# A change to a kernel

A Trainium2 kernel in Tile. Each change is traced through the code before it is run; then its result is given, and at the end why.

## The inputs

From the reference program:

~~~python
D_MODEL = 1024
BATCH = 1
SEQ = 256
DEPTH = 2
GRID_W = 64
CTX_LEN = 256
N_EVEN = (DEPTH + 1) // 2
N_ODD = DEPTH // 2
MLA_HEADS = 8
QK_NOPE_DIM = 64
QK_ROPE_DIM = 32
QK_HEAD_DIM = QK_NOPE_DIM + QK_ROPE_DIM
V_HEAD_DIM = 64
Q_LORA_RANK = 384
KV_LORA_RANK = 256
QK_SCALE = QK_HEAD_DIM ** -0.5
ROPE_BASE = 10000.0
BLOCK_Q = 128
CONV_GROUPS = 8
CONV_GROUP_DIM = 64
CONV_DIM = CONV_GROUPS * CONV_GROUP_DIM
CONV_WIDTH = 3
CONV_OFFSET = Q_LORA_RANK + KV_LORA_RANK + QK_ROPE_DIM
IN_PROJ_DIM = CONV_OFFSET + 3 * CONV_DIM
MIX_OUT_DIM = MLA_HEADS * V_HEAD_DIM + CONV_DIM
FOURIER_GROUPS = 4
FOURIER_GROUP_DIM = D_MODEL // FOURIER_GROUPS
D_FF = ((8 * D_MODEL + 3 * 256 - 1) // (3 * 256)) * 256
EPS = 1e-6
DEPTH_2 = 1
MIX_WIDTH = D_MODEL
HEAD_DIM = 64
ATTN_WIDTH = MIX_WIDTH // 2
N_Q_HEADS = ATTN_WIDTH // HEAD_DIM
N_KV_HEADS = 2
KV_GROUP = N_Q_HEADS // N_KV_HEADS
KV_WIDTH = N_KV_HEADS * HEAD_DIM
WINDOW = 128
ATTN_BLOCK = 128
LRU_BLOCKS = 8
LRU_C = 8.0
def setup_inputs(seed=0):
    out = dict(first_inputs(seed))
    for name, value in second_inputs(seed + 1).items():
        if name != "x":
            out[name + "_2"] = value
    return out
def setup_inputs(seed=0):
    import zlib
    import numpy as np
    out = dict(_drawn_inputs(seed))
    spreads = {}
    factors = {'ctx': 2.976,
     'norm2_g': 2.867,
     'q_norm_g': 8.0,
     'kv_norm_g': 8.0,
     'q_gain': 8.0,
     'k_gain': 8.0,
     'g_mix_2': 3.084,
     'conv_b_2': 16.395,
     'b_rg_a_2': 64.0,
     'b_rg_x_2': 63.091,
     'sinks_2': 64.0,
     'g_attn_out_2': 25.178,
     'g_lru_out_2': 26.847,
     'b_router_2': 44.168,
     'b_gu_2': 60.262,
     'b_down_2': 64.0,
     'b_ada_2': 2.77,
     'g_ffn_2': 8.0}
    for name, (base, spread) in spreads.items():
        noise = np.random.default_rng([zlib.crc32(name.encode()), seed]).standard_normal(out[name].shape)
        drawn = base * np.exp(spread * noise) if base else spread * noise
        out[name] = __import__('jax').numpy.asarray(drawn.astype(out[name].dtype))
    for name, factor in factors.items():
        out[name] = (out[name] * factor).astype(out[name].dtype)
    return out
~~~

## The kernel

This version passes the check below. Parts that the changes do not touch are left out, as marked.

~~~python
from contextlib import ExitStack
import concourse.bass as bass
import concourse.tile as tile
from concourse import mybir
from concourse.bass import ds
from concourse.masks import make_identity
from concourse._compat import with_exitstack
F32 = mybir.dt.float32
F32R = mybir.dt.float32r
BF16 = mybir.dt.bfloat16
I32 = mybir.dt.int32
AF = mybir.ActivationFunctionType
# ... lines 13 to 16 left out
D = 1024
T = 256
NK = D // 128
# ... lines 20 to 66 left out
def kernel_body(ctx: ExitStack, tc: tile.TileContext, I, cst_in, att_in, dft_in, out, dbg=None):
# ... lines 68 to 70 left out
    V = nc.vector
    mm = nc.tensor.matmul
    const = ctx.enter_context(tc.tile_pool(name="const", bufs=1))
    psp = ctx.enter_context(tc.tile_pool(name="psp", bufs=1, space=PSUM))
    class Banks:
        def __init__(self, *ids):
            self.ids, self.n = ids, 0
        def __call__(self, name):
            b = self.ids[self.n % len(self.ids)]
            self.n += 1
            return psp.tile([128, 512], F32, tag=f"b{b}", name=name)
    ps_acc, ps_mm, ps_aux = Banks(0, 1, 2, 3), Banks(4, 5), Banks(6, 7)
    ident = const.tile([128, 128], F32, name="ident")
    make_identity(nc, ident)
    cst = const.tile([128, C_ROUTE], F32, name="cst")
    ones = const.tile([128, 128], F32, name="ones")
    V.memset(ones, 1.0)
    eps = const.tile([128, 1], F32, name="eps")
    V.memset(eps, EPS)
    class Ring:
# ... lines 91 to 113 left out
        def fill(self, most=1000):
            while self.loaded < len(self.specs) and most > 0:
# ... lines 116 to 130 left out
        def ahead(self):
            while self.u_split < min(len(self.units), self.u_used + self.la, self.hold):
# ... lines 133 to 200 left out
    def add_ffn(layer, between=None):
        w1, w3, w2 = I["ffn_w1"][layer], I["ffn_w3"][layer], I["ffn_w2"][layer]
        for f0 in range(0, NF, 4):
# ... lines 204 to 215 left out
            for j in range(n):
# ... lines 217 to 220 left out
                ring.units.append((i2, u_rows(D, j), last))
# ... lines 222 to 265 left out
    ring.add(spec_rows(w_out2, 4, 4), [u_rows(D, j) for j in range(4)])
    ring.add(load_wattn, [u_rows(D, j) for j in range(4)])
# ... lines 268 to 282 left out
    vrow("g_mix", I["g_mix_2"][0].rearrange("(a b) -> a b", b=128))
    vrow("g_ffn", I["g_ffn_2"][0].rearrange("(a b) -> a b", b=128))
    vrow("qng", I["q_norm_g"][0].rearrange("(a b) -> a b", b=128))
    vrow("kvng", I["kv_norm_g"][0].rearrange("(a b) -> a b", b=128))
    vrow("cw", I["conv_w"][0].rearrange("w (a b) -> (w a) b", b=128))
    vrow("cw2", I["conv_w_2"][0].rearrange("w (a b) -> (w a) b", b=128))
    vrow("cb2", I["conv_b_2"][0].rearrange("(a b) -> a b", b=128))
    vrow("ba", I["b_rg_a_2"][0].rearrange("(a c) b -> a (c b)", c=2))
    vrow("bx", I["b_rg_x_2"][0].rearrange("(a c) b -> a (c b)", c=2))
    vrow("lam", I["lru_lambda_2"][0].rearrange("(a b) -> a b", b=128))
    vrow("glru", I["g_lru_out_2"][0].rearrange("(a b) -> a b", b=128))
    NV1 = sum(a.shape[0] for a in vr)
    VT1["gattn"] = NV1
    xT = const.tile([128, NK, T], F32, tag="x", name="xT")
    vt1 = const.tile([128, 128], F32, name="vt1")
    mods = {k: const.tile([128, 48], F32, name=f"mod{k}") for k in (0, 1, 2, "c")}
    rp = ctx.enter_context(tc.tile_pool(name="rp", bufs=1))
    ring.add_slots(rp, 4, "r")
    p1 = ExitStack()
    pc = p1.enter_context(tc.tile_pool(name="pc", bufs=1))
    att = pc.tile([128, C_ATT], F32, name="att")
    vt0 = pc.tile([128, 128], F32, name="vt0")
    cT = pc.tile([128, NK, 32], F32, name="cT")
    c2T = pc.tile([128, NK, 32], F32, name="c2T")
    qkg = pc.tile([128, 2, 96], F32, name="qkg")
    gcol = pc.tile([96, 2], F32, name="gcol")
    sinkb = pc.tile([128, 8], F32, name="sinkb")
    sp = p1.enter_context(tc.tile_pool(name="sp", bufs=1))
    ring.pool, ring.nb, ring.la = sp, 3, 0
    hp = p1.enter_context(tc.tile_pool(name="hp", bufs=1))
    wk = p1.enter_context(tc.tile_pool(name="wk", bufs=1))
    def new_h(name):
        return (hp.tile([128, NK, T], F32R, tag="hhi", name=f"{name}hi", bufs=1),
                hp.tile([128, NK, T], F32R, tag="hlo", name=f"{name}lo", bufs=1))
    def mm3(ps, w, x, start, stop):
        mm(ps, w[0], x[0], start=start, stop=False)
        mm(ps, w[0], x[1], start=False, stop=False)
        mm(ps, w[1], x[0], start=False, stop=stop)
    def by_k(unit, width=128, nk=NK):
        return [u[:, :nk * width].rearrange("p (k n) -> p k n", k=nk) for u in unit]
    def gemm(ps, unit, x, nk=NK, width=128):
        wh, wl = by_k(unit, width, nk)
        for k in range(nk):
            mm3(ps, (wh[:, k], wl[:, k]), (x[0][:, k], x[1][:, k]), k == 0, k == nk - 1)
    def gemm_together(pss, units, x, widths=None):
        ws = [by_k(u, widths[j] if widths else 128) for j, u in enumerate(units)]
        for k in range(NK):
            for ps, (wh, wl) in zip(pss, ws):
                mm3(ps, (wh[:, k], wl[:, k]), (x[0][:, k], x[1][:, k]), k == 0, k == NK - 1)
    class Stats:
        def __init__(self, bank, n, width):
            self.ps = bank("ssq")
            self.n, self.scale = n, float(width) ** -0.5
            self.sqs, self.i = [], 0
        def sq(self, src):
            t = wk.tile([128, T], F32, tag="sq", name="sq", bufs=2)
# ... lines 339 to 350 stand in the diff
        for k in range(n):
            st.sq(src(k))
            st.mm()
        return st.finish()
    def affine(g, mod, c0):
        A = wk.tile([128, NK], F32, tag="affA", name="affA", bufs=2)
        V.scalar_tensor_tensor(A, mod[:, c0 + 8:c0 + 16], 1.0, g, op0=ALU.add, op1=ALU.mult)
        return A, mod[:, c0:c0 + 8]
    def split(hi, lo, src):
        act(hi, src, AF.Identity)
        V.tensor_tensor(lo, src, hi.bitcast(F32), ALU.subtract)
    def modulate(src, rs, A, B, dst):
        fs = []
        for k in range(NK + 1):
            if k < NK:
                f = wk.tile([128, T], F32, tag="nt", name="nt", bufs=3)
                V.scalar_tensor_tensor(f, src[:, k], A[:, k:k + 1], rs, op0=ALU.mult, op1=ALU.mult)
                act(dst[0][:, k], f, AF.Identity, bias=B[:, k:k + 1])
                fs.append(f)
            if k:
                V.scalar_tensor_tensor(dst[1][:, k - 1], fs[k - 1], B[:, k - 1:k], dst[0][:, k - 1].bitcast(F32),
                                       op0=ALU.add, op1=ALU.subtract)
    class Ada:
        def __init__(self, key, g, bank):
            self.key, self.g, self.bank = key, g, bank
            self.stat = c2T if key == 2 else cT
            bias = (vt0[:, 0:48], vt0[:, 48:96], vt1[:, 0:48])[key]
            self.outs = [(0, mods[key], bias)] + ([(1, mods["c"], bias)] if (key, g) == (0, 0) else [])
        def step(self, q):
            rid = ada_specs[self.key, self.g][q]
            assert rid < ring.loaded
            raw = ring.tiles[rid].rearrange("p (k n) -> p k n", k=2)
            if q == 0:
                self.ps = self.bank("adaps")
            for kk in range(2):
                k = 2 * q + kk
                for c in range(4):
                    mm(self.ps[32 * c:32 * c + 32, :], self.stat[:, k], raw[:, kk, 512 * c:512 * c + 512],
                       start=(k == 0), stop=(k == NK - 1))
            ring.done(rid)
        def finish(self):
            g = self.g
            ev = wk.tile([128, 512], F32, tag="adaev", name="adaev", bufs=1)
            act(ev, self.ps, AF.Identity)
            pt = self.bank("adat")
            for j in range(4):
                nc.tensor.transpose(pt[:, 128 * j:128 * j + 128], ev[:, 128 * j:128 * j + 128], ident)
            pv = pt.rearrange("p (j q c) -> p q j c", j=4, q=4)
            for c, mod, bias in self.outs:
                V.tensor_tensor(mod[:, 16 * g:16 * g + 16].rearrange("p (q j) -> p q j", q=4), pv[:, :, :, c],
                                bias[:, 16 * g:16 * g + 16].rearrange("p (q j) -> p q j", q=4), ALU.add)
    mr = ExitStack()
    mxr = mr.enter_context(tc.tile_pool(name="mxr", bufs=1, side="right"))
    s1 = ExitStack()
    mx = s1.enter_context(tc.tile_pool(name="mx", bufs=1))
    def t8(shape, dt, name):
        return mx.tile(shape, dt, tag="t8", bufs=4, name=name)
    vc = mx.tile([24, 128], F32, tag="qs", bufs=2, name="vc")
    for j, nm in enumerate(("c", "c_ctx", "c_2")):
        a = I[nm]
        a = a[0] if len(a.shape) == 2 else a
        nc.sync.dma_start(vc[8 * j:8 * j + 8, :], a.rearrange("(a b) -> a b", b=128))
    xt = t8([128, 2, D], F32, "xt")
    nc.sync.dma_start(xt, I["x"][0].rearrange("(a p) d -> p a d", p=128))
    ring.fill(2)
    ct = t8([128, 2, D], F32, "ct")
    nc.sync.dma_start(ct, I["ctx"][0].rearrange("(a p) d -> p a d", p=128))
    v0 = mx.tile([128, 128], F32, tag="qs", bufs=2, name="v0")
    nc.sync.dma_start(v0[0:96, :], I["ada_b"].rearrange("l (a b) -> (l a) b", b=128))
    nc.sync.dma_start(v0[96:112, :], I["norm1_g"].rearrange("l (a b) -> (l a) b", b=128))
    nc.sync.dma_start(v0[112:128, :], I["norm2_g"].rearrange("l (a b) -> (l a) b", b=128))
    v1 = mx.tile([128, 128], F32, tag="kn", bufs=1, name="v1")
    r0 = 0
    for a in vr:
        nc.scalar.dma_start(v1[r0:r0 + a.shape[0], :], a)
        r0 += a.shape[0]
    nc.scalar.dma_start(v1[r0:r0 + 4, :].rearrange("p (h b) -> p h b", h=2),
                        I["g_attn_out_2"][0].rearrange("(h a b) -> a h b", h=2, b=64))
    NV1 = r0 + 4
    ring.fill()
    def row(ap, n):
        return bass.AP(tensor=ap.tensor, offset=ap.offset, ap=[[0, 128], [1, n]])
    nc.gpsimd.dma_start(qkg[:, 0], row(I["q_gain"], 96))
    nc.gpsimd.dma_start(qkg[:, 1], row(I["k_gain"], 96))
    nc.gpsimd.dma_start(sinkb, row(I["sinks_2"], 8))
    V.memset(gcol, 1.0)
    for j, nm in enumerate(("q_gain", "k_gain")):
        nc.gpsimd.dma_start(gcol[0:64, j:j + 1], I[nm][0, 0:64].rearrange("(a b) -> a b", b=1))
    V.memset(cT, 0.0)
    V.memset(c2T, 0.0)
    pv = ps_aux("pvc")
    nc.tensor.transpose(pv[:, :24], vc, ident[:24, :24])
    pvr = pv[:, :24].rearrange("p (j k) -> p k j", j=3)
    act(cT[:, :, 0:2], pvr[:, :, 0:2], AF.Silu)
    act(c2T[:, :, 0:1], pvr[:, :, 2:3], AF.Identity)
    def vcol(key, n):
        return vt1[:, VT1[key]:VT1[key] + n]
    def to_feature(src, dst):
        pb = Banks(6, 7)
        for j in range(4):
            ps = pb("tr")
            for k2 in range(2):
                for a in range(2):
                    nc.tensor.transpose(ps[:, 256 * k2 + 128 * a:256 * k2 + 128 * a + 128],
                                        src[:, a, (2 * j + k2) * 128:(2 * j + k2 + 1) * 128], ident)
# ... lines 456 to 471 stand in the diff
    ada.step(3)
    nc.sync.dma_start(att, att_in)
    ada.finish()
    h = new_h("h0")
    A, B = affine(vt0[:, 96:104], mods[0], 0)
    ring.la = 3
    ring.ahead()
    modulate(xT, rs, A, B, h)
    A, B = affine(vt0[:, 96:104], mods["c"], 0)
    hc = (t8([128, NK, T], F32R, "hchi"), t8([128, NK, T], F32R, "hclo"))
    ckg = mx.tile([128, 2, 512], F32, tag="c4", bufs=2, name="ckg")
    sqk = mx.tile([128, 2, 512], F32, tag="c4", bufs=2, name="sqk")
    cqg = mx.tile([128, 3, T], F32, tag="d3", bufs=1, name="cqg")
    sqq = mx.tile([128, 3, T], F32, tag="tmp", bufs=1, name="sqq")
    kpT = mx.tile([32, 512], F32, tag="qs", bufs=2, name="kpT")
    pg = Banks(0, 1, 2, 4, 5)
    units = ring.take(3)
    pss = [pg("cq")[:, :T] for j in range(3)]
    gemm_together(pss, units, h)
    ring.la = 2
    ring.ahead()
    for j in range(3):
        act(sqq[:, j], pss[j], AF.Square, scale=384 ** -0.5)
        V.tensor_scalar(cqg[:, j], pss[j], vcol("qng", 3)[:, j:j + 1], None, op0=ALU.mult)
    modulate(cxT, rsc, A, B, hc)
    cc = mx.tile([128, 4, T], F32, name="cc")
    later = []
    def flush():
        for f in later:
            f()
        later.clear()
    def conv_c(j):
        ps = pg("cvc")
        gemm(ps[:, :T], ring.take(), h)
        act(cc[:, j], ps[:, :T], AF.Identity)
    conv_c(0)
    conv_c(1)
    for j in range(2):
        u = ring.take()
        ps = pg("ckv")
        gemm(ps[:, :T], u, h)
        gemm(ps[:, T:], u, hc)
        act(sqk[:, j], ps, AF.Square, scale=256 ** -0.5)
        act(ckg[:, j], ps, AF.Identity, scale=vcol("kvng", 2)[:, j:j + 1])
    u = ring.take()
    ps = pg("kpe")
    gemm(ps[:32, :T], u, h, width=32)
    gemm(ps[:32, T:], u, hc, width=32)
    act(kpT, ps[:32], AF.Identity)
    sT = (mxr.tile([128, 4, T], F32R, name="sThi"), mxr.tile([128, 4, T], F32R, name="sTlo"))
    aT = (mxr.tile([128, 4, T], F32R, name="aThi"), mxr.tile([128, 4, T], F32R, name="aTlo"))
    def conv_u(j):
        ps = pg("cvu")
        gemm(ps[:, :T], ring.take(), h)
        def rest():
            zz = mx.tile([128, T + 2], F32, tag="zz", bufs=2, name="zz")
# ... lines 528 to 536 left out
        ps = pg("cvb")
# ... lines 538 to 542 left out
    ads = [Ada(0, g, Banks(3)) for g in (1, 2)]
    ads[0].step(0)
    conv_c(2)
    ps = ps_aux("ssq6")
    for j in range(6):
        n = 3 if j < 2 else 2
        for k in range(n):
            lt = sqq[:, k, 128 * j:128 * j + 128] if j < 2 else sqk[:, k, 128 * (j - 2):128 * (j - 2) + 128]
            mm(ps[:, j:j + 1], lt, ones[:, 0:1], start=(k == 0), stop=(k == n - 1))
    r6 = mx.tile([128, 6], F32, name="r6")
    act(r6, ps[:, :6], AF.Sqrt, bias=eps)
    V.reciprocal(r6, r6)
    kpe = mx.tile([128, 4, 32], F32, name="kpe")
    ps = ps_aux("kpet")
    for a in range(4):
        nc.tensor.transpose(ps[:, 32 * a:32 * a + 32], kpT[:, 128 * a:128 * a + 128], ident[:32, :32])
# ... lines 559 to 561 left out
    def rope(dst, src, a, nh):
        s = src.rearrange("p h (r x d) -> p h r x d", r=2, x=2)
        d = dst.rearrange("p h (r x d) -> p h r x d", r=2, x=2)
        c = cs(C_COS, a)[:, None].to_broadcast([128, nh, 2, 8])
        sn = cs(C_SIN, a)[:, None].to_broadcast([128, nh, 2, 8])
# ... lines 567 to 579 left out
    def heads_to_T(src, dst, gc, a):
        for hh in range(2):
            ps = ps_aux("hT")
            for j in range(4):
                nc.tensor.transpose(ps[:96, 128 * j:128 * j + 128], src[:, 4 * hh + j], ident)
# ... lines 585 to 588 left out
    def q_part(a):
# ... lines 590 to 600 left out
        V.tensor_reduce(ms, tmp, axis=AX.X, op=ALU.add)
        act(ms, ms, AF.Sqrt, bias=eps, scale=1.0 / 96)
        V.reciprocal(ms, ms)
        V.tensor_tensor(qs, qs, ms[:, :, None].to_broadcast([128, 8, 96]), ALU.mult)
        V.tensor_tensor(tmp[:, :, 64:96], qs[:, :, 64:96], qkg[:, 0, 64:96][:, None].to_broadcast([128, 8, 32]), ALU.mult)
        rope(qs[:, :, 64:96], tmp[:, :, 64:96], a, 8)
        return lambda: heads_to_T(qs, qT, gcol[:, 0:1], a)
    def k_part(a):
# ... lines 609 to 624 left out
        V.tensor_scalar(ms, ms, sp1, None, op0=ALU.add)
        act(ms, ms, AF.Sqrt, bias=eps, scale=1.0 / 96)
        V.reciprocal(ms, ms)
        V.tensor_tensor(kf[:, :, 0:64], kn, ms[:, :, None].to_broadcast([128, 8, 64]), ALU.mult)
# ... lines 629 to 635 left out
        V.tensor_tensor(kf[:, :, 64:96], kr.to_broadcast([128, 8, 32]), ms[:, :, None].to_broadcast([128, 8, 32]), ALU.mult)
        return lambda: heads_to_T(kf, kT, gcol[:, 1:2], a)
    t_q = [q_part(0)]
    conv_c(3)
    t_q.append(q_part(1))
    ring.done(r_uq)
    ads[0].step(1)
    t_k = [k_part(0)]
    t_q[0]()
    ads[0].step(2)
    t_k.append(k_part(1))
    t_q[1]()
    t_k[0]()
    ads[0].step(3)
    t_k.append(k_part(2))
    ads[0].finish()
    conv_u(0)
    t_k[1]()
    t_k.append(k_part(3))
    ring.done(r_ukv)
    flush()
    conv_u(1)
    t_k[2]()
    conv_u(2)
    t_k[3]()
    flush()
    fills = [lambda: conv_u(3)]
    for j in range(4):
        fills += [lambda j=j: ads[1].step(j), lambda j=j: conv_b(j)]
    fills.append(ads[1].finish)
    fills.reverse()
    def fill(n=1):
        for _ in range(n):
            if fills:
                fills.pop()()
    sc_ps = {}
    steps = [(hd, a) for hd in range(8) for a in range(2)]
    pg = Banks(4, 5)
    psc = Banks(0, 1, 2)
    def scores(i):
        if i < len(steps):
            hd, a = steps[i]
            ps = psc("sc")
            mm(ps, qT[0][:, hd, 128 * a:128 * a + 128], kT[hd // 4][:, hd % 4], start=True, stop=True)
            sc_ps[i] = ps
    ms_, ps_ = {}, {}
    def soft_exp(i):
        if i < len(steps):
            ps = sc_ps.pop(i)
            m1 = mx.tile([128, 2], F32, tag="m1", name="m1", bufs=3)
            V.tensor_reduce(m1[:, 0:1], ps, axis=AX.X, op=ALU.max)
            V.tensor_scalar(m1[:, 0:1], m1[:, 0:1], -QSCALE, None, op0=ALU.mult)
            p = mx.tile([128, 512], F32, tag="qs", name="p", bufs=2)
            act(p, ps, AF.Exp, bias=m1[:, 0:1], scale=QSCALE, accum_out=m1[:, 1:2])
            ms_[i], ps_[i] = m1, p
    for i in range(2):
        scores(i)
    soft_exp(0)
    pT = {}
# ... lines 695 to 704 stand in the diff
            pT[hd] = mx.tile([128, 4, T], F32, tag="c4", name="pT", bufs=2)
        pp = ps_aux("pT")
        for j in range(4):
            nc.tensor.transpose(pp[:, 128 * j:128 * j + 128], p[:, 128 * j:128 * j + 128], ident)
        act(pT[hd][:, :, 128 * a:128 * a + 128], pp.rearrange("p (j t) -> p j t", j=4), AF.Identity)
        if a == 1 and hd % 2 == 1:
            pav = pg("av")
            for j in range(4):
                for e in range(2):
                    mm(pav[64 * e:64 * e + 64, :T], vv[:, j, hd - 1 + e], pT[hd - 1 + e][:, j],
                       start=(j == 0), stop=(j == 3))
            def rest(pav=pav, n=hd // 2):
                act(aT[0][:, n], pav[:, :T], AF.Identity)
                V.tensor_tensor(aT[1][:, n], pav[:, :T], aT[0][:, n].bitcast(F32), ALU.subtract)
            later.append(rest)
    flush()
    fill(100)
    flush()
    s1.close()
    s2 = ExitStack()
    stages = [p1, s2]
    fp = s2.enter_context(tc.tile_pool(name="fp", bufs=1))
    ring.add_slots(fp, 3, "f")
    ring.fill()
    def out_proj(xa, xb, gate, st):
        pr = Banks(4, 5)
        order = [4, 5, 6, 7, 0, 1, 2, 3]
        for n in range(NK):
            wh, wl = by_k(ring.take())
            ps = pr("op")[:, :T]
# ... lines 735 to 745 stand in the diff
        if dbg == stage:
            nc.sync.dma_start(out, xT)
            for z in stages[::-1]:
                z.close()
            return True
        return False
    mr.close()
    rq = ctx.enter_context(tc.tile_pool(name="rq", bufs=1, side="right"))
    bias = rq.tile([96, 3 * D], BF16, name="bias")
    wr = rq.tile([128, NK, NE], F32, name="wr")
    brow = rq.tile([128, NE], F32, name="brow")
    ls = rq.tile([128, 6, 4], F32, name="ls")
    if finish("mix0"):
        return
    def ffn(mod, gain, st, gap, mid=None, extra=()):
        extra = list(extra)
        h = new_h("hf")
# ... lines 763 to 772 stand in the diff
        def second(f, g, u):
            wh, wl = [z.rearrange("p (n m) -> p n m", m=128) for z in u]
            last = f == NF - 1
            for n in range(NK):
# ... lines 777 to 788 stand in the diff
                u1, u3, u2 = ring.take(3)
                p1_, p3_ = pr("h1")[:, :T], pr("h3")[:, :T]
                gemm_together([p1_, p3_], [u1, u3], h)
                gap.finish()
                ring.la = 2
                ring.ahead()
            else:
                u1, u3 = ring.take(), ring.take()
                ps = pr("h13")
                p1_, p3_ = ps[:, :T], ps[:, T:]
                gemm(p1_, u1, h)
                gemm(p3_, u3, h)
            s = fp.tile([128, T], F32, tag="silu", name="silu", bufs=2)
            act(s, p1_, AF.Silu)
            V.tensor_tensor(s, s, p3_, ALU.mult)
            g = (fp.tile([128, T], F32R, tag="ghi", name="ghi", bufs=2), fp.tile([128, T], F32R, tag="glo", name="glo", bufs=2))
            split(g[0], g[1], s)
            if f:
                u2 = ring.take()
            if pend is not None:
                second(*pend)
            pend = (f, g, u2)
            if f > 2 and extra:
                extra.pop(0)()
            if mid is not None and 12 <= f < 16:
                mid.step(f - 12)
# ... lines 815 to 822 stand in the diff
        return
    h = new_h("h1")
# ... lines 825 to 835 stand in the diff
    ff = h
    p_y, p_z = Banks(4, 5), Banks(0, 1)
    Ys = {}
    def dft_features(g):
        Y = (yp.tile([128, 2, 512], F32R, tag="Yhi", name="Yhi", bufs=2), yp.tile([128, 2, 512], F32R, tag="Ylo", name="Ylo", bufs=2))
        for a in range(2):
            ps = p_y("y1")
            for k in range(2):
                sl = slice(128 * a, 128 * a + 128)
                mm3(ps, (h[0][:, 2 * g + k, sl], h[1][:, 2 * g + k, sl]), (tw[0][:, k], tw[1][:, k]), k == 0, k == 1)
            for s, sg in ((0, 1.0), (1, -1.0)):
                sl = slice(256 * s, 256 * s + 256)
                act(Y[0][:, a, sl], ps[:, sl], AF.Identity, scale=sg)
                V.scalar_tensor_tensor(Y[1][:, a, sl], ps[:, sl], sg, Y[0][:, a, sl].bitcast(F32), op0=ALU.mult, op1=ALU.subtract)
        Ys[g] = Y
    def dft_tokens(g):
        Y = Ys.pop(g)
        for lh in range(2):
            ps = p_z("y2")[:, :T]
            n = 0
            for a in range(2):
                for s in range(2):
                    c0 = 256 * s + 128 * lh
                    mm3(ps, (Y[0][:, a, c0:c0 + 128], Y[1][:, a, c0:c0 + 128]),
                        (tw[0][:, a, 256 * s:256 * s + 256], tw[1][:, a, 256 * s:256 * s + 256]), n == 0, n == 3)
                    n += 1
            act(ff[0][:, 2 * g + lh], ps, AF.Identity)
            V.tensor_tensor(ff[1][:, 2 * g + lh], ps, ff[0][:, 2 * g + lh].bitcast(F32), ALU.subtract)
    for g in range(4):
        dft_features(g)
        if g == 0:
            gap.finish()
        if g:
            dft_tokens(g - 1)
    dft_tokens(3)
    st = Stats(Banks(7), NK, D)
    ring.la = 2
    ring.ahead()
# ... lines 874 to 884 stand in the diff
    s5 = ExitStack()
    stages.append(s5)
    bp = s5.enter_context(tc.tile_pool(name="bp", bufs=1))
    braw = bp.tile([96, 3 * D], F32, name="braw")
    for j in range(3):
        nc.gpsimd.dma_start(braw[32 * j:32 * j + 32, 0:2 * D], I["b_gu_2"][0])
        nc.gpsimd.dma_start(braw[32 * j:32 * j + 32, 2 * D:], I["b_down_2"][0])
    nc.gpsimd.dma_start(wr, I["w_router_2"][0].rearrange("(k p) e -> p k e", p=128))
    nc.gpsimd.dma_start(brow, row(I["b_router_2"], NE))
    nc.gpsimd.dma_start(cst, cst_in)
    def split_bias(j):
        c = slice(512 * j, 512 * j + 512)
        V.tensor_copy(bias[:, c], braw[:, c])
        for j in (1, 2, 2):
            sl = slice(32 * j, 32 * j + 32)
            V.tensor_tensor(braw[sl, c], braw[sl, c], bias[sl, c], ALU.subtract)
            V.tensor_copy(bias[sl, c], braw[sl, c])
    def log_sigmoid():
        lam = vcol("lam", 4)
        V.tensor_scalar(ls[:, 0], lam, -1.0, None, op0=ALU.mult)
        V.tensor_tensor(ls[:, 1], lam, ls[:, 0], ALU.min)
        act(ls[:, 1], ls[:, 1], AF.Exp)
        V.tensor_scalar(ls[:, 2], ls[:, 1], 2.0, None, op0=ALU.add)
        V.reciprocal(ls[:, 2], ls[:, 2])
        V.tensor_tensor(ls[:, 1], ls[:, 1], ls[:, 2], ALU.mult)
        V.tensor_tensor(ls[:, 2], ls[:, 1], ls[:, 1], ALU.mult)
        V.tensor_scalar(ls[:, 3], ls[:, 2], 1.0 / 19, 1.0 / 17, op0=ALU.mult, op1=ALU.add)
        for q in (15, 13, 11, 9, 7, 5, 3, 1):
            V.tensor_tensor(ls[:, 3], ls[:, 3], ls[:, 2], ALU.mult)
            V.tensor_scalar(ls[:, 3], ls[:, 3], 1.0 / q, None, op0=ALU.add)
        V.scalar_tensor_tensor(ls[:, 3], ls[:, 3], 2.0, ls[:, 1], op0=ALU.mult, op1=ALU.mult)
        V.scalar_tensor_tensor(ls[:, 3], ls[:, 0], 0.0, ls[:, 3], op0=ALU.max, op1=ALU.add)
        V.tensor_scalar(ls[:, 4], ls[:, 3], -8.0, None, op0=ALU.mult)
        V.tensor_scalar(ls[:, 5], ls[:, 3], 8.0, None, op0=ALU.mult)
    st = ffn(mods[1], vt0[:, 120:128], st, Ada(2, 0, Banks(6)),
             extra=[lambda j=j: split_bias(j) for j in range(6)] + [log_sigmoid])
    if finish("ffn1"):
        return
    s5.close()
    h = new_h("h2")
# ... lines 925 to 935 stand in the diff
    m2 = s4.enter_context(tc.tile_pool(name="m2", bufs=1))
    ring.fill()
    wg = [m2.tile([128, 4, 128], F32, name=f"wg{j}") for j in range(2)]
    for j, nm in enumerate(("w_rg_a_2", "w_rg_x_2")):
        V.memset(wg[j], 0.0)
        for e in range(2):
            nc.gpsimd.dma_start(wg[j][64 * e:64 * e + 64, :, 64 * e:64 * e + 64],
                                I[nm][0].rearrange("(a e) i j -> e i a j", e=2)[e])
    def t4(name, tag=None):
        return m2.tile([128, 4, T], F32, tag=tag or name, name=name)
    xc, th, gr, gi, gx, q2 = t4("xc"), t4("th"), t4("gr"), t4("gi"), t4("gx"), t4("q2", "q2")
    cw2 = vcol("cw2", 16).rearrange("p (w a) -> p w a", w=4)
    pg = Banks(4, 5)
    def conv2(j, ps):
        act(xc[:, j], ps, AF.Identity, bias=vcol("cb2", 4)[:, j:j + 1], scale=cw2[:, 3, j:j + 1])
        for w in range(3):
            s = 3 - w
            V.scalar_tensor_tensor(xc[:, j, s:], ps[:, :T - s], cw2[:, w, j:j + 1], xc[:, j, s:],
                                   op0=ALU.mult, op1=ALU.add)
    def product(name, ps=None):
        if ps is None:
            ps = pg(name)[:, :T]
        gemm(ps, ring.take(), h)
        return ps
    b3 = Banks(0, 1, 2, 3)
    pss = [b3("xr")[:, :T] for j in range(3)]
    gemm_together(pss, ring.take(3), h)
    gap.finish()
    ring.la, ring.hold = 2, u_out
    ring.ahead()
    pss.append(product("xr", b3("xr")[:, :T]))
    for i in range(4):
        conv2(i, pss[i])
        act(q2[:, i], product("q2"), AF.Identity)
    def gates(j):
        ps = b4("gate")
        for e in range(2):
            mm(ps[:, T * e:T * e + T], wg[e][:, j], xc[:, j], start=True, stop=True)
        act(gr[:, j], ps[:, :T], AF.Sigmoid, bias=vcol("ba", 4)[:, j:j + 1])
        act(gi[:, j], ps[:, T:], AF.Sigmoid, bias=vcol("bx", 4)[:, j:j + 1])
    b4 = Banks(0, 1, 2, 6)
    for j in range(4):
        gates(j)
    for j in range(4):
        act(th[:, j], gr[:, j], AF.Tanh, scale=ls[:, 5, j:j + 1])
    kz = m2.tile([128, 2, T], F32, name="kz")
    V.memset(kz, 0.0)
    ps = product("k2")
    act(kz[0:64, 0], ps[0:64], AF.Identity)
    act(kz[64:128, 1], ps[64:128], AF.Identity)
    ps = product("v2")
    vT = m2.tile([128, T], F32, name="vT")
    act(vT, ps, AF.Identity)
    v2 = m2.tile([128, 2, 128], F32, name="v2")
    ps = ps_aux("v2t")
    for a in range(2):
        nc.tensor.transpose(ps[:, 128 * a:128 * a + 128], vT[:, 128 * a:128 * a + 128], ident)
# ... lines 993 to 995 left out
    V.tensor_copy(identb, ident)
# ... lines 997 to 999 left out
    b6, b4 = Banks(6, 2), Banks(4)
    P_S = [(0, 1), (2, 3), (0, 1)]
    sc2, p2, sm2, pT2 = {}, {}, {}, {}
    def scores2(g):
        for b in range(2):
            ps = psp.tile([128, 512], F32, tag=f"b{P_S[g][b]}", name="sc2")
            sc2[g, b] = ps
            if g == 0:
                mm(ps, identb, maskb[:, 1:2].to_broadcast([128, 4, 128]), start=True, stop=False)
                for i in range(2):
                    mm(ps[:, T * i:T * i + T], q2[:, 2 * b + i, 0:128], kz[:, :, 0:128], start=False, stop=(i == 1))
            else:
                mm(ps, identb, maskb[:, None].to_broadcast([128, 2, 2, 128]), start=True, stop=False)
                mm(ps, q2[:, 2 * (g - 1) + b, 128:256], kz, start=False, stop=True)
    def soft2(g):
# ... lines 1015 to 1024 left out
        for c in range(nh):
            act(p[:, c], sc2[g, c // m][:, L * (c % m):L * (c % m) + L], AF.Exp, bias=sm[:, 1, c:c + 1], scale=0.125,
# ... lines 1027 to 1029 left out
    def norm2(g):
# ... lines 1031 to 1033 left out
        V.reciprocal(sm[:, 3, :nh], sm[:, 3, :nh])
        for b in range(2):
            sl = slice(nh // 2 * b, nh // 2 * b + nh // 2)
            V.tensor_tensor(p[:, sl], p[:, sl], sm[:, 3, sl][:, :, None].to_broadcast([128, nh // 2, L]), ALU.mult)
    def trans2(g):
        pf = p2[g].rearrange("p h l -> p (h l)")
        t = m2.tile([128, 8, 128], F32, tag=("pT0", "pT1", "q2")[g], name="pT2")
        for b in range(2):
            ps = b6("pT2")
            for j in range(4):
                nc.tensor.transpose(ps[:, 128 * j:128 * j + 128], pf[:, 128 * (4 * b + j):128 * (4 * b + j) + 128], ident)
# ... lines 1045 to 1048 left out
    ada = Ada(2, 2, Banks(7))
    for q in range(2):
        ada.step(q)
# ... lines 1052 to 1057 left out
        ps = pg("xg")
# ... lines 1059 to 1075 left out
    V.scalar_tensor_tensor(th, u2, 1.0, th, op0=ALU.add, op1=ALU.mult)
    V.tensor_scalar(th, th, 0.0, None, op0=ALU.max)
    act(th, th, AF.Sqrt)
# ... lines 1079 to 1098 left out
    for q in (2, 3):
        ada.step(q)
    ada.finish()
# ... lines 1102 to 1104 left out
    def group_sum(sq, ps):
        for k in range(4):
            mm(ps, ones, sq(k), start=(k == 0), stop=(k == 3))
        return ps
    def group_scale(ps):
        r = wk.tile([128, T], F32, tag="rstd", name="rsg", bufs=2)
        act(r, ps, AF.Sqrt, bias=eps)
        V.reciprocal(r, r)
# ... lines 1113 to 1115 left out
    rs = group_scale(ss_l)
    mg = new_h("mg")
    for k in range(4):
        f = wk.tile([128, T], F32, tag="nt", name="nt", bufs=3)
        V.scalar_tensor_tensor(f, lru[:, k], vcol("glru", 4)[:, k:k + 1], rs, op0=ALU.mult, op1=ALU.mult)
        split(mg[0][:, 4 + k], mg[1][:, 4 + k], f)
    rs = group_scale(ss_a)
    for c in range(2):
        sl = slice(128 * c, 128 * c + 128)
        f = m2.tile([128, 4, 128], F32, tag=f"pT{c}", name="af")
        V.tensor_tensor(f, O[c].rearrange("p (i t) -> p i t", i=4), vcol("gattn", 4)[:, :, None].to_broadcast([128, 4, 128]), ALU.mult)
        V.tensor_tensor(f, f, rs[:, None, sl].to_broadcast([128, 4, 128]), ALU.mult)
        split(mg[0][:, 0:4, sl], mg[1][:, 0:4, sl], f)
    ab = rq.tile([128, 2, NK], F32, name="ab")
    A, B = affine(vcol("g_ffn", 8), mods[2], 24)
    V.tensor_copy(ab[:, 0], A)
    V.tensor_copy(ab[:, 1], B)
    A, B = ab[:, 0], ab[:, 1]
    wra = rq.tile([128, NK, NE], F32, name="wra")
    V.tensor_tensor(wra, wr, A[:, :, None].to_broadcast([128, NK, NE]), ALU.mult)
# ... lines 1136 to 1143 left out
    for k in (4, 5, 6, 7, 0, 1, 2, 3):
# ... lines 1145 to 1147 left out
        if k == 7:
            ps = pg("rb")
            for j in range(NK):
                mm(ps[:, :NE], B[:, j:j + 1].to_broadcast([128, 128]), wr[:, j], start=(j == 0), stop=(j == NK - 1))
            V.tensor_tensor(brow, brow, ps[:, :NE], ALU.add)
    if dbg == "mix2":
        for n in range(NK):
            V.scalar_tensor_tensor(xT[:, n], half(n), gt[:, n:n + 1], xT[:, n], op0=ALU.mult, op1=ALU.add)
    if finish("mix2"):
# ... lines 1157 to 1165 left out
    xtok = mc.tile([128, 2, D], F32, name="xtok")
    oh0 = mc.tile([96, 128], BF16, name="oh0")
    V.tensor_copy(oh0, esel[0:96, 0:1].to_broadcast([96, 128]))
# ... lines 1169 to 1175 left out
    def residual_gate():
        for j in range(2):
            ps = pr("gtb")
            for k in range(4):
                c = 40 + 4 * j + k
                mm(ps[:, 128 * k:128 * k + 128], mods[2][:, c:c + 1].to_broadcast([128, 128]), ident, start=True, stop=True)
            act(gtb[:, 512 * j:512 * j + 512], ps, AF.Identity)
    def by_token(n):
        for a in range(2):
            sl = slice(128 * a, 128 * a + 128)
            nc.tensor.transpose(p_t[a][n // 4][:, 128 * (n % 4):128 * (n % 4) + 128], xT[:, n, sl], ident)
            mm(p_lg[a][:, :NE], xT[:, n, sl], wra[:, n], start=(n == 0), stop=(n == NK - 1))
    for n in range(NK):
        V.scalar_tensor_tensor(xT[:, n], half(n), gt[:, n:n + 1], xT[:, n], op0=ALU.mult, op1=ALU.add)
# ... lines 1190 to 1195 left out
        if n % 4 == 3:
            j = n // 4
            act(junk, p_t[0][j], AF.Square, scale=float(D) ** -0.5, accum_out=ssp[:, 0, j:j + 1])
            if j == 0:
                act(junk, p_t[1][j], AF.Square, scale=float(D) ** -0.5, accum_out=ssp[:, 1, j:j + 1])
# ... lines 1201 to 1203 left out
    V.scalar_tensor_tensor(junk2, xtok[:, 1, 512:], 1.0 / D, xtok[:, 1, 512:], op0=ALU.mult, op1=ALU.mult, accum_out=ssp[:, 1, 1:2])
# ... lines 1205 to 1207 left out
    act(rtok, rtok, AF.Sqrt, bias=eps)
    V.reciprocal(rtok, rtok)
    pr = Banks(6, 7)
    gtb = mc.tile([128, D], F32, name="gtb")
# ... lines 1212 to 1215 left out
    def start_gu(oh, n):
        gu = [ps_acc(f"gu{c}") for c in range(4)]
        for c in range(4):
            mm(gu[c][:n], oh[:, :n], bias[:, 512 * c:512 * c + 512], start=True, stop=False)
        return gu
    gu = start_gu(oh0, CAPS[0])
    gfin = mc.tile([128, D], F32, name="gfin")
    nc.gpsimd.dma_start(gfin, row(I["g_final_2"], D))
# ... lines 1224 to 1238 left out
    for a in range(2):
        act(ex[:, a], lg[:, a], AF.Exp, bias=mx0[:, a, 0:1])
    ps = pr("pos")
    mm(ps[:, 0:NE], umat, mask[:, 0], start=True, stop=True)
    mm(ps[:, NE:2 * NE], ones, mask[:, 0], start=True, stop=False)
# ... lines 1244 to 1246 left out
    def gates_all():
        for a in range(2):
            V.scalar_tensor_tensor(gateu[:, a], ex[:, a], 1.0, mask[:, a], op0=ALU.mult, op1=ALU.mult, accum_out=mx0[:, a, 1:2])
        V.reciprocal(mx0[:, :, 1:2], mx0[:, :, 1:2])
        V.tensor_tensor(gateu, gateu, mx0[:, :, 1:2].to_broadcast([128, 2, NE]), ALU.mult)
# ... lines 1252 to 1259 left out
    def rank():
        ps = pr("cnt")
        for a in range(2):
            mm(ps[:, :NE], ones, mask[:, a], start=(a == 0), stop=(a == 1))
# ... lines 1264 to 1267 left out
        V.scalar_tensor_tensor(rk[:, 2], rk[:, 1], rs1[:, 0:1], ones[:, :NE], op0=ALU.is_gt, op1=ALU.mult, accum_out=rs1[:, 2:3])
# ... lines 1269 to 1271 left out
        ps = ps_mm("ex")
# ... lines 1273 to 1275 left out
    def overflow():
        ps = ps_mm("nr")
        mm(ps[:, :NE], ones[0:NE], rk[0:NE, 0], start=True, stop=True)
# ... lines 1279 to 1281 left out
        V.tensor_tensor_scan(ov[:, 0], ones[:, :NE], rk[:, 2], 0.0, op0=ALU.mult, op1=ALU.add)
# ... lines 1283 to 1285 left out
    def turn():
        ps = ps_mm("pgT")
        for j in range(2):
            for a in range(2):
                nc.tensor.transpose(ps[0:NE, 256 * j + 128 * a:256 * j + 128 * a + 128], pg2[:, j, a], ident)
# ... lines 1291 to 1294 left out
        ps = ps_mm("pgP")
# ... lines 1296 to 1304 left out
    acc = const.tile([128, 2, D], F32, tag="x", name="acc")
# ... lines 1306 to 1324 left out
    def onehot(parts, cols):
        oh = mp.tile([96, 128], BF16, tag="oh", name="oh", bufs=2)
        for sl, c in zip(parts, cols):
            V.tensor_copy(oh[:, sl], c.to_broadcast([96, sl.stop - sl.start]))
        return oh
    def gather(S, n, j, xg):
        ps = ps_aux("xg")
# ... lines 1332 to 1335 left out
        for k in range(4):
            f = 4 * j + k
            act(xg[:, f, :n], ps[:, 128 * k:128 * k + n], AF.Identity, bias=B[:, f:f + 1], scale=A[:, f:f + 1])
    def new_xg():
        return mp.tile([128, NK, 128], F32, tag="xg", name="xg", bufs=1)
    def back(W, n):
        ps = ps_aux("WT")
        for a in range(2):
            nc.tensor.transpose(ps[:n, 128 * a:128 * a + 128], W[:, a, :n], ident)
# ... lines 1345 to 1372 left out
    def act_T(g, n, c, aT):
        ps = ps_aux("aT")
        for k in range(4):
            nc.tensor.transpose(ps[:, 128 * k:128 * k + n], g[c][:n, 128 * k:128 * k + 128], ident[:n, :n])
        act(aT[:, 4 * c:4 * c + 4, :n], ps.rearrange("p (k s) -> p k s", k=4)[:, :, :n], AF.Identity)
    def start_y(oh, n):
        ys = [ps_mm(f"y{c}") for c in range(2)]
        for c in range(2):
            mm(ys[c][:n], oh[:, :n], bias[:, 2 * D + 512 * c:2 * D + 512 * c + 512], start=True, stop=False)
# ... lines 1382 to 1391 left out
    def gated(ys, n):
        y = mp.tile([128, D], F32, tag="y", name="y", bufs=1)
# ... lines 1394 to 1396 left out
    def combine(y, WT, n, base, cs=(0, 1)):
        for c in cs:
            for a in range(2):
                ps = ps_aux("cb")
# ... lines 1401 to 1422 left out
    def queue(n):
        nonlocal nq
        while nq < min(n, len(order)):
# ... lines 1426 to 1428 left out
    class Final:
        def __init__(self, t):
            self.o = t[:, :2 * D].rearrange("p (a d) -> p a d", a=2)
            self.sq = t[:, 2 * D:2 * D + 512]
            self.r = mp.tile([128, 4], F32, tag="fin", name="fin", bufs=1)
        def half(self, c):
            sl = slice(512 * c, 512 * c + 512)
            for a in range(2):
                act(self.sq, acc[:, a, sl], AF.Square, scale=float(D) ** -0.5, accum_out=self.r[:, 2 * c + a:2 * c + a + 1])
                if c == 0:
                    V.tensor_tensor(self.o[:, a, sl], acc[:, a, sl], gfin[:, sl], ALU.mult)
        def write(self):
            r = self.r[:, 0:2]
            V.tensor_tensor(r, r, self.r[:, 2:4], ALU.add)
            act(r, r, AF.Sqrt, bias=eps)
            V.reciprocal(r, r)
# ... lines 1445 to 1448 left out
    def overflow_items():
# ... lines 1450 to 1452 left out
        with tc.For_i(0, trips, 1):
            ot = mp.tile([128, 4, NE], F32, tag="ot", name="ot", bufs=1)
            o1 = mp.tile([128, 10], F32, tag="o1", name="o1", bufs=1)
            V.scalar_tensor_tensor(ot[:, 0], ov[:, 0], cnt, ones[:, :NE], op0=ALU.is_le, op1=ALU.mult, accum_out=o1[:, 0:1])
# ... lines 1457 to 1533 left out
    act(mc.tile([128, 1], F32, name="dummy"), eps, AF.Sqrt)
# ... lines 1535 to 1538 left out
    y = mp.tile([128, D], F32, tag="y", name="y", bufs=1)
# ... lines 1540 to 1549 left out
            final = Final(slot[0].tile([128, 4096], F32, tag=slot[1], name="of", bufs=1))
# ... lines 1551 to 1583 left out
~~~

## The check

Each version is built for the chip and then run in the instruction-level simulator with its race detector on. The run must end, and the outputs must be finite and agree with the reference within bounds. A version can fail by a data race, a semaphore race, a deadlock, NaN or inf, wrong values, a read of memory that it has not written, or a refusal by the build. The simulator fills memory that was never written with NaN and refuses most reads of bytes that still belong to an earlier tile. Tile gives a tile its slot at its first write; tiles of one tag take their slots in the order in which the code first writes them, while other ready work may be reordered; a deadlock over slots is found when the kernel is built.

## Change 1, to the kernel above

~~~diff
--- before.py
+++ after.py
@@ -339,12 +339,30 @@
             act(t, src, AF.Square, scale=self.scale)
             self.sqs.append(t)
         def mm(self):
-            mm(self.ps[:, :T], ones, self.sqs[self.i], start=(self.i == 0), stop=(self.i == self.n - 1))
-            self.i += 1
-        def finish(self):
-            rs = wk.tile([128, T], F32, tag="rstd", name="rstd", bufs=2)
-            act(rs, self.ps[:, :T], AF.Sqrt, bias=eps)
-            V.reciprocal(rs, rs)
+            while self.i < len(self.sqs):
+                for a in range(2):
+                    mm(self.ps[:, a:a + 1], self.sqs[self.i][:, 128 * a:128 * a + 128], ones[:, 0:1],
+                       start=(self.i == a == 0), stop=(self.i == self.n - 1 and a == 1))
+                self.i += 1
+        def rsqrt(self):
+            self.r = wk.tile([128, 2], F32, tag="r2", name="r2", bufs=2)
+            act(self.r, self.ps[:, :2], AF.Sqrt, bias=eps)
+            V.reciprocal(self.r, self.r)
+        def spread(self):
+            for a in range(2):
+                mm(self.ps[:, 256 + 128 * a:384 + 128 * a], self.r[:, a:a + 1].to_broadcast([128, 128]), ident, start=True, stop=True)
+            return self.ps[:, 256:]
+        def finish(self, step=None):
+            if step:
+                step(0)
+            self.mm()
+            self.rsqrt()
+            if step:
+                step(1)
+            rs = self.spread()
+            if step:
+                step(2)
+                step(3)
             return rs
     def stats(src, n, width, bank):
         st = Stats(bank, n, width)
@@ -456,16 +474,16 @@
             V.tensor_copy(dst[:, 2 * j:2 * j + 2, :], ps.rearrange("p (k t) -> p k t", k=2))
     ada = Ada(0, 0, Banks(3))
     to_feature(xt, xT)
-    rs = stats(lambda k: xT[:, k], NK, D, Banks(0))
+    rs = stats(lambda k: xT[:, k], NK, D, Banks(4))
     ada.step(0)
     ada.step(1)
     cxT = t8([128, NK, T], F32, "cxT")
     to_feature(ct, cxT)
-    rsc = stats(lambda k: cxT[:, k], NK, D, Banks(0))
-    pv = ps_aux("pv0")
+    rsc = stats(lambda k: cxT[:, k], NK, D, Banks(7))
+    pv = Banks(6)("pv0")
     nc.tensor.transpose(pv[:, :128], v0, ident)
     V.tensor_copy(vt0, pv[:, :128])
-    pv = ps_aux("pv1")
+    pv = Banks(6)("pv1")
     nc.tensor.transpose(pv[:, :NV1], v1[:NV1, :], ident[:NV1, :NV1])
     V.tensor_copy(vt1[:, :NV1], pv[:, :NV1])
     ada.step(2)
@@ -695,10 +713,10 @@
     for i, (hd, a) in enumerate(steps):
         scores(i + 2)
         soft_exp(i + 1)
-        flush()
         m1, p = ms_.pop(i), ps_.pop(i)
         V.reciprocal(m1[:, 1:2], m1[:, 1:2])
         V.tensor_scalar(p, p, m1[:, 1:2], None, op0=ALU.mult)
+        flush()
         if i % 2:
             fill(1)
         if a == 0:
@@ -735,11 +753,9 @@
             for i, k in enumerate(order):
                 x = xa if k < 4 else xb
                 mm3(ps, (wh[:, k], wl[:, k]), (x[0][:, k % 4], x[1][:, k % 4]), i == 0, i == NK - 1)
+            st.mm()
             V.scalar_tensor_tensor(xT[:, n], ps, gate[:, n:n + 1], xT[:, n], op0=ALU.mult, op1=ALU.add)
             st.sq(xT[:, n])
-            if n:
-                st.mm()
-        st.mm()
     st = Stats(Banks(7), NK, D)
     out_proj(aT, sT, mods[0][:, 16:24], st)
     def finish(stage):
@@ -763,10 +779,7 @@
         A, B = affine(gain, mod, 24)
         ring.la = 3
         ring.ahead()
-        for q in range(4):
-            gap.step(q)
-        rs = st.finish()
-        modulate(xT, rs, A, B, h)
+        modulate(xT, st.finish(gap.step), A, B, h)
         accs = [ps_acc(f"w2_{j}") for j in range(4)]
         pr = Banks(4, 5)
         nst = Stats(Banks(7), NK, D)
@@ -777,12 +790,11 @@
                 ps = accs[n // 2][:, T * (n % 2):T * (n % 2) + T]
                 mm3(ps, (wh[:, n], wl[:, n]), g, f == 0 and n % 2 == 0, last and n % 2 == 1)
                 if last and n % 2:
+                    nst.mm()
                     for m in (n - 1, n):
                         V.scalar_tensor_tensor(xT[:, m], accs[m // 2][:, T * (m % 2):T * (m % 2) + T],
                                                mod[:, 40 + m:41 + m], xT[:, m], op0=ALU.mult, op1=ALU.add)
                         nst.sq(xT[:, m])
-                        if m > 1:
-                            nst.mm()
         pend = None
         for f in range(NF):
             if f == 0:
@@ -815,8 +827,6 @@
                 if f == 15:
                     mid.finish()
         second(*pend)
-        nst.mm()
-        nst.mm()
         return nst
     st = ffn(mods[0], vt0[:, 112:120], st, Ada(1, 0, Banks(6)), Ada(1, 2, Banks(6)))
     if finish("ffn0"):
@@ -825,11 +835,8 @@
     ring.la = 3
     ring.ahead()
     gap = Ada(1, 1, Banks(6))
-    for q in range(4):
-        gap.step(q)
-    rs = st.finish()
     A, B = affine(vt0[:, 104:112], mods[1], 0)
-    modulate(xT, rs, A, B, h)
+    modulate(xT, st.finish(gap.step), A, B, h)
     s3 = ExitStack()
     yp = s3.enter_context(tc.tile_pool(name="yp", bufs=1))
     tw = [u.rearrange("p (a b) -> p a b", a=2) for u in ring.take(1)[0]]
@@ -874,11 +881,9 @@
     for n in range(NK):
         ps = p_y("wf")[:, :T]
         gemm(ps, ring.take(), ff)
+        st.mm()
         V.scalar_tensor_tensor(xT[:, n], ps, mods[1][:, 16 + n:17 + n], xT[:, n], op0=ALU.mult, op1=ALU.add)
         st.sq(xT[:, n])
-        if n:
-            st.mm()
-    st.mm()
     s3.close()
     if finish("mix1"):
         return
@@ -925,11 +930,8 @@
     ring.la = 3
     ring.ahead()
     gap = Ada(2, 1, Banks(6))
-    for q in range(4):
-        gap.step(q)
-    rs = st.finish()
     A, B = affine(vcol("g_mix", 8), mods[2], 0)
-    modulate(xT, rs, A, B, h)
+    modulate(xT, st.finish(gap.step), A, B, h)
     s2.close()
     s4 = ExitStack()
     stages.append(s4)
~~~

### Trace

1. The hunks in order.
   - `Stats`: `mm` drains pending squares into columns 0 and 1 of the bank. `rsqrt` uses new tag `r2`. `spread` writes columns 256 to 511. `finish` may interleave `step`, and returns a PSUM slice instead of an SBUF tile.
   - Opening: the x statistics move from bank 0 to 4, the ctx statistics from 0 to 7. `pv0` and `pv1` are pinned to bank 6.
   - Attention loop: `flush()` moves below the scaling of `p`.
   - `out_proj`, the last trip of `second`, and the `wf` loop: `mm` is called before the new squares, and the trailing calls go.
   - `ffn`, h1, h2: the steps go into `finish`, and `rs` is passed inline.

2. Mathematics of `mm`. The stationary operand is `sqs[i][:, 128a:128a+128]`, [128 features, 128 tokens]; the moving one is `ones[:, 0:1]`. The output is [128 tokens, 1] in column a. Eight blocks sum to the mean square, since `sq` scales by `width ** -0.5`. `rsqrt` computes sqrt(mean + eps) and its reciprocal into [128, 2]. `spread` multiplies `r` broadcast to [128, 128] by `ident`: out[m, n] = r[n, a]. Column ranges are 256:384 and 384:512, so `self.ps[:, 256:]` is [128, 256], token t in column t on every partition. That is what the old all-ones product gave.

3. Do the accumulate flags hold for two columns in one bank? Trip i=0, a=0 has `start` true (`0 == 0 == 0`) and, as the Trainium skill's PSUM page states, clears the bits of the whole 2 KiB bank over the written quadrants, here all four. Trip i=0, a=1 has start false; its bit is clear, so it overwrites. Trip i=3 adds in both columns. Trip i=7, a=1 carries stop. No second start falls between, and the columns are disjoint. Matmuls complete in program order on TensorE. The pair is emitted adjacently with inputs from the same tiles, in the same form as `f == 0 and n % 2 == 0` for the halves of `accs`. The flags give the right sums.

4. Does the start=True in `spread` destroy anything? Its first matmul needs `r`, which is made from `ps[:, :2]`, so the reads precede it. The second start clears bits but not data, so columns 256:384 keep their values. Both use start, so both overwrite. Nothing accumulates afterwards.

5. Operand legality. ACT reads PSUM [128, 2] in fp32. The reciprocal is in place in SBUF. A broadcast fp32 stationary operand against `ident` is a matmul of SBUF operands into PSUM, with 128 output columns. In `modulate`, `V.scalar_tensor_tensor(f, src[:, k], A[:, k:k + 1], rs, ...)` has tensor inputs xT in SBUF and rs in PSUM: one PSUM tensor input, the number VectorE may take. Output `f` is SBUF. DVE never writes `rs`.

6. Who owns bank 4 while the first `rs` lives? It is written by `stats(xT)` and last read by `modulate(xT, rs, ...)`. Between: `ada` uses bank 3, `to_feature(ct)` 6 and 7, ctx statistics 7, `pv0`/`pv1` bank 6. The following `pg = Banks(0, 1, 2, 4, 5)` gives 0, 1, 2 to the three `cq` tiles. Bank 4 goes to `conv_c(0)`, emitted after both modulates. No allocation in between requests bank 4, so neither a wait cycle nor overwriting arises.

7. Who owns bank 7 while `rsc` lives? The ctx transposes used 6, 7, 6, 7 and each was copied out by `V.tensor_copy`. The statistics tile then takes 7. `modulate(cxT, rsc, ...)` comes after `gemm_together`, which uses 0, 1, 2. Had `pv0` stayed on `ps_aux` it would take bank 7, but the pin to 6 removes that. Later `ps_aux` numbering: formerly `ssq6` was call 3, bank 7; now call 1, bank 7. Two calls vanished, so the parity is intact, and `ssq6` is emitted after the modulate.

8. Square slots: tag `sq` has two buffers. `stats`: sq, mm, one alive at a time. `out_proj`: n=0, `mm` finds an empty list, then sq 0. n=1 drains 0, then sq 1. n=4 drains 3, then sq 4. n=7 drains 6, then sq 7, which `finish` drains as i=7 with stop. At most two slots are needed.
   `second`: n=1, nothing drained, sq 0 and 1. n=3 drains both before sq 2 and 3 are first written. n=5 drains 2, 3. n=7 drains 4, 5 and writes 6, 7; `finish` drains them. A third undrained square never appears, so slot reuse always has an earlier reader to wait on.
   The `wf` loop repeats the `out_proj` pattern.

9. Bank 7 across layers. In `ffn`, rs occupies bank 7 through `modulate`; `nst` gets its tile object later and first writes on the last f at n=3. `gap` and `mid` are on bank 6, `accs` on 0 to 3, `pr` on 4 and 5. After h1 the DFT uses 4, 5, 0, 1; the new `st` writes bank 7 at wf n=1. After h2, `Ada(2, 2, Banks(7))` and `ps_aux("v2t")` are emitted after the modulate. Each modulate depends on earlier work only, so the wait for bank 7 ends.

10. Interleaved steps. Order is step 0, remaining column sums, rsqrt, step 1, spread, steps 2 and 3. `Ada.step` accumulates into bank 6 and the statistics into bank 7, so the start flags do not meet. All four steps still precede `gap.finish()`, and q runs 0, 1, 2, 3, so `self.ps` exists from q == 0 and stop arrives at k == 7. For h1 and h2 `affine` now comes before `finish`; it reads `mods` columns 0:16 set by the preceding ffn's `gap.finish()`. No removed `rs` name is read in the printed lines before `group_scale` assigns it.

11. The moved `flush()`. It crosses only the reciprocal on `m1` and the scale of `p`; neither allocates a tile. `rest` reads `pav` and writes `aT`, with defaults binding pav and n. At i=3 the pair is queued, at i=4 it is flushed, still before the next `fill(1)` at i=5 requests bank 4 or 5. The conv closures' lines are partly left out; the printed ones name neither `p` nor `m1`. After i=15 the loop's trailing `flush()` drains the last one.

12. Space: `r2` adds two [128, 2] buffers, 16 data bytes per partition plus any padding. Tag `rstd` remains for `group_scale`. Growth is tiny and the total cannot be formed.

13. Forecast: the riskiest new access is VectorE reading `rsc` from bank 7 long after it is made; `pv = Banks(6)("pv0")` and its twin keep that bank free until `modulate(cxT, rsc, A, B, hc)`. The two-column accumulation is second, closed by the single start at i == a == 0. Rounding changes only slightly, with fp32 sums and an identity product. No fault follows from the printed lines; a pass is expected.

Verdict before the run: it passes the check (chance of passing: 88 in 100).

### Result

The version passed the check.

## Why change 1 passed

A near version deadlocked:

~~~text
DeadlockException: Deadlock detected!
Tile sq_270 (needed by I-271, InstActivation from kernel.py::339) is waiting for a slot of tag 'sq' (without tag= or offset=, a tile's tag is its name) of pool 'wk' (bufs=2); all of that tag's slots are held by sq_262, sq_266.
Tile ssq_261 (needed by I-264, InstMatmult from kernel.py::344) is waiting for a slot of tag 'b0' of pool 'psp' (bufs=1); all of that tag's slots are held by ssq_177.
Tile raw6_313 (needed by I-314, InstDMACopy from kernel.py::169) is waiting for a slot of tag 'r2' of pool 'rp' (bufs=1); all of that tag's slots are held by raw2_137.
[cut]
~~~

From that version to this one:

~~~diff
--- before.py
+++ after.py
@@ -475,14 +475,14 @@
     ada = Ada(0, 0, Banks(3))
     to_feature(xt, xT)
-    rs = stats(lambda k: xT[:, k], NK, D, Banks(0))
+    rs = stats(lambda k: xT[:, k], NK, D, Banks(4))
     ada.step(0)
     ada.step(1)
     cxT = t8([128, NK, T], F32, "cxT")
     to_feature(ct, cxT)
-    rsc = stats(lambda k: cxT[:, k], NK, D, Banks(0))
-    pv = ps_aux("pv0")
+    rsc = stats(lambda k: cxT[:, k], NK, D, Banks(7))
+    pv = Banks(6)("pv0")
     nc.tensor.transpose(pv[:, :128], v0, ident)
     V.tensor_copy(vt0, pv[:, :128])
-    pv = ps_aux("pv1")
+    pv = Banks(6)("pv1")
     nc.tensor.transpose(pv[:, :NV1], v1[:NV1, :], ident[:NV1, :NV1])
     V.tensor_copy(vt1[:, :NV1], pv[:, :NV1])
~~~

The change makes `rs` a PSUM slice, `return self.ps[:, 256:]`, so a statistics bank now stays occupied until `modulate` has read it. The tight place is the opening, where two such slices live at once. `rs = stats(lambda k: xT[:, k], NK, D, Banks(4))` and `rsc = stats(..., Banks(7))` give them separate banks. `ada` uses bank 3, the ctx transposes end before `rsc` takes 7, and the three `cq` tiles take 0, 1, 2.

The near version had `Banks(0)` in both calls. Its message says `ssq_261` waits for tag `b0`, held by `ssq_177`: the ctx statistics wait for the x statistics, whose last reader `modulate(xT, rs, A, B, h)` stands later. That reader needs `ada.finish()`, hence `ada.step(2)` and `ada.step(3)`, matmuls written behind the blocked `InstMatmult` I-264. This closing link is likely; the cut message does not print it. `sq_270` waits likewise, with both `sq` slots held.

`Banks(6)("pv0")` matters too. `ps_aux` would give bank 7, held by `rsc` until `modulate(cxT, rsc, A, B, hc)`, which needs `vt0`, copied from that very tile: a cycle (not run).

The deciding rule, that a one-buffer tag is released only after all accessors, comes from the message and the way Tile releases tiles.

On a chip. No chip run of this version is shown, and a pass in the simulator leaves that open.

The trace in hindsight. Steps 6 and 7 decided it: they gave each live slice an owner and checked every bank request up to its `modulate`. Recounted: `ps_aux` is called for `pvc`, formerly `pv0` and `pv1`, then `ssq6`, so `ssq6` takes bank 7 before and after; `conv_c(0)` is the first to take bank 4 from `pg`; `r2` in `wk` adds 2 × 8 = 16 data bytes per partition, plus padding. Step 7 said that `pv0` would take bank 7 but did not follow this to the cycle through `vt0`. Step 11 rested in part on the left-out convolution lines. The pass settles the doubts over slots, the moved `flush()` and the two-column accumulation in the simulator.

To carry over. When a result that was copied to SBUF is instead returned as a PSUM slice, follow its bank to the last reader and check that no tile of the same one-buffer tag is first written before then, above all one that this reader's own inputs need.
